# A change to a kernel

A Trainium2 kernel in Tile. Each change is traced through the code before it is run; then its result is given, and at the end why.

## The inputs

From the reference program:

~~~python
D_MODEL = 1024
BATCH = 1
SEQ = 512
DEPTH = 4
DEC_BATCH = 8
DEC_SEQ = 1
PAST_LEN = 512
PAGE_SIZE = 128
N_MIXERS = 3
N_A = (DEPTH + 2) // 3
N_B = (DEPTH + 1) // 3
N_C = DEPTH // 3
NSA_HEADS = 16
NSA_KV_HEADS = 4
NSA_GROUP = NSA_HEADS // NSA_KV_HEADS
HEAD_DIM = D_MODEL // NSA_HEADS
Q_WIDTH = NSA_HEADS * HEAD_DIM
KV_WIDTH = NSA_KV_HEADS * HEAD_DIM
NSA_IN = Q_WIDTH + 6 * KV_WIDTH + 3 * NSA_HEADS
CMP_LEN = 32
CMP_STRIDE = 16
SLC_BLOCK = 64
TOP_N = 16
WINDOW = 512
Q_BLOCK = 128
FORCE_BONUS = 1e3
ATTN_SCALE = HEAD_DIM ** -0.5
NEG_INF = -1e30
GMLP_WIDTH = D_MODEL
GMLP_GROUPS = 8
GMLP_GROUP_DIM = GMLP_WIDTH // GMLP_GROUPS
GMLP_CHUNK = 128
HGRN_EXPAND = 128
HGRN_HEADS = D_MODEL // HGRN_EXPAND
HGRN_DK = HGRN_EXPAND
HGRN_DV = D_MODEL // HGRN_HEADS
HGRN_WIDTH = HGRN_HEADS * HGRN_DK
HGRN_CHUNK = 64
FFN_HIDDEN = ((8 * D_MODEL + 3 * 256 - 1) // (3 * 256)) * 256
DEEPNORM_ALPHA = (2 * DEPTH) ** 0.25
DEEPNORM_BETA = (8 * DEPTH) ** -0.25
~~~

The reference program's inputs, by name, type and shape:

~~~text
x_prompt: float32 [1, 512, 1024]
x_sample: float32 [8, 1, 1024]
cache_cmp_kv: float32 [2, 40, 128, 2, 4, 64]
cache_slc_kv: float32 [2, 40, 128, 2, 4, 64]
cache_win_kv: float32 [2, 8, 512, 2, 4, 64]
state_hgrn: float32 [1, 8, 8, 128, 128]
page_table: int32 [8, 4]
ln_gain: float32 [4, 2, 1024]
ln_bias: float32 [4, 2, 1024]
ffn_w_in: float32 [4, 1024, 5632]
ffn_w_out: float32 [4, 2816, 1024]
nsa_w_in: float32 [2, 1024, 2608]
nsa_b_gate: float32 [2, 48]
nsa_w_cmp: float32 [2, 2, 32, 64, 64]
nsa_pe_cmp: float32 [2, 2, 32, 64]
nsa_w_out: float32 [2, 1024, 1024]
gmlp_w_in: float32 [1, 1024, 2048]
gmlp_b_in: float32 [1, 2048]
gmlp_ln_v: float32 [1, 2, 1024]
gmlp_w_sp: float32 [1, 8, 128, 128]
gmlp_b_sp: float32 [1, 8, 128]
gmlp_w_out: float32 [1, 1024, 1024]
hgrn_w_in: float32 [1, 1024, 4096]
hgrn_lb_logits: float32 [4, 1024]
hgrn_norm_gain: float32 [1, 128]
hgrn_w_out: float32 [1, 1024, 1024]
~~~

## The kernel

This version passes the check below. Parts that the changes do not touch are left out, as marked.

~~~python
from contextlib import ExitStack
import concourse.bass as bass
import concourse.tile as tile
from concourse import mybir
from concourse._compat import with_exitstack
FT = mybir.dt.float32
FR = mybir.dt.float32r
I32 = mybir.dt.int32
AF = mybir.ActivationFunctionType
OP = mybir.AluOpType
AX = mybir.AxisListType
DEPTH = 4
TP, TS = 512, 8
T = TP + TS
HS = ((0, 256), (256, 520))
ALPHA = (2 * DEPTH) ** 0.25
EPS = 1e-5
CH = (8, 7, 7)
NFF = sum(CH)
SLOTS = 38
WM, WV = 3, 0
HORD, HF, HW, BUILD, SW0, SWAIT, HRATE, EARLY = (0, 1, 2, 3), 6, 1, 3, 0, 8, 2, 6
LAG, PVLAG, DEFER = 2, 3, 1
RATE, RATE2, CRATE, STEPS = 4, 4, 1, 1
CWAIT, EWAIT, AHEAD = 8, 5, 5
LN_EXP, SIGMOID, GELU, SILU = 6, 2, 10, 18
def chain(*gs):
    for g in gs:
        yield from g
def alternate(*gs):
    live = list(gs)
    while live:
        for x in list(live):
            try:
                next(x)
                yield
            except StopIteration:
                live.remove(x)
def wait(n):
    for _ in range(n):
        yield
def step(g, n):
    for _ in range(n):
        next(g, None)
def run(g):
    for _ in g:
        pass
class Weights:
    def __init__(self, net):
        self.net, self.nc = net, net.nc
        self.src, self.raw, self.hl = [], {}, {}
        self.nd = self.ncv = 0
        self.rawn, self.ahead = 3, 2
        self.sub = (None, None)
    def plan(self, aps):
        i0 = len(self.src)
        self.src += aps
        return list(range(i0, len(self.src)))
    def dma(self):
        ap = self.src[self.nd]
        t = self.net.flat(FT)
        self.nc.sync.dma_start(t[:, :ap.shape[1]], ap)
        self.raw[self.nd] = t
        self.nd += 1
    def conv(self):
        i = self.ncv
        while self.nd <= i:
            self.dma()
        n = self.src[i].shape[1]
        r = self.raw.pop(i)
        h, l = self.net.flat(FR), self.net.flat(FR)
        c = (n // 256) * 128
        for a, b in ((0, c), (c, n)):
            self.nc.scalar.copy(h[:, a:b], r[:, a:b])
            (self.sub[a > 0] or self.nc.vector).tensor_sub(l[:, a:b], r[:, a:b], h[:, a:b].bitcast(FT))
        self.hl[i] = (h, l)
        self.ncv += 1
    def need(self, i):
        lim = min(len(self.src), i + 1 + self.ahead)
        while self.ncv < lim:
            self.conv()
        while self.nd < min(len(self.src), self.ncv + self.rawn):
            self.dma()
        return self.hl[i]
    def done(self, i):
        del self.hl[i]
class Split:
    def __init__(self, net):
        self.net, self.h, self.l = net, {}, {}
        self.pend = {}
    def pair(self, j):
        if j not in self.h:
            self.h[j], self.l[j] = self.net.slot(FR), self.net.slot(FR)
        return self.h[j], self.l[j]
    def put(self, k, c0, c1, src):
        h, l = self.pair(k // 2)
        self.net.split(h[:, k % 2, c0:c1], l[:, k % 2, c0:c1], src)
    def put2(self, j, c0, c1, src):
        h, l = self.pair(j)
        self.net.split(h[:, :, c0:c1], l[:, :, c0:c1], src)
    def get(self, k, c0, c1):
        for i in (c0, -k):
            if i in self.pend:
                run(self.pend.pop(i))
        return self.h[k // 2][:, k % 2, c0:c1], self.l[k // 2][:, k % 2, c0:c1]
class Net:
    def __init__(self, ctx, tc, a):
        self.tc, self.nc, self.a = tc, tc.nc, a
        self.cp = ctx.enter_context(tc.tile_pool(name="cp", bufs=1))
        self.gp = ctx.enter_context(tc.tile_pool(name="gp", bufs=SLOTS))
        self.sm = ctx.enter_context(tc.tile_pool(name="sm", bufs=2))
        self.pp = ctx.enter_context(tc.tile_pool(name="pp", bufs=8, space=bass.MemoryType.PSUM))
        self.W = Weights(self)
        self.x = self.cp.tile([128, 8, T], FT, name="x")
        self.X = Split(self)
        self.par = []
        self.tab, self.regs, self.later, self.bound = None, {}, [], None
    def ps(self):
        return self.pp.tile([128, 512], FT, name="ps", tag="ps")
    def slot(self, dt=FT):
        return self.gp.tile([128, 2, 528], dt, name="g", tag="g")
    def flat(self, dt=FT):
        return self.slot(dt).rearrange("p a b -> p (a b)")
    def small(self, name, n, bufs=1, dt=FT):
        return self.sm.tile([128, n], dt, name=name, tag=name, bufs=bufs)
    def row(self):
        return self.sm.tile([128, 264], FT, name="row", tag="row", bufs=8)
    def setup(self):
# ... lines 129 to 136 left out
        self.ones = self.cp.tile([128, 128], FT, name="ones")
        nc.gpsimd.memset(self.ones, 1.0 / 1024)
        self.ones8 = self.cp.tile([128, 128], FT, name="ones8")
        nc.gpsimd.memset(self.ones8, 1.0 / 128)
        self.eps = self.cp.tile([128, 1], FT, name="eps")
        nc.gpsimd.memset(self.eps, EPS)
        self.ident = self.cp.tile([128, 128], FT, name="ident")
        nc.scalar.dma_start(self.ident, a["ident"])
        gb = self.cp.tile([128, 9, 2, 8], FT, name="lngb")
        nc.scalar.dma_start(gb, a["ln_gb"])
        self.gb = gb
        self.gn = self.cp.tile([128, 9, 8], FT, name="lngn")
        nc.gpsimd.tensor_scalar(self.gn, gb[:, :, 0, :], -0.5, None, op0=OP.mult)
        self.ptt = self.cp.tile([1, 32], I32, name="ptt")
        nc.scalar.dma_start(self.ptt, a["page_table"].rearrange("a b -> (a b)")[None, :])
# ... lines 152 to 155 left out
        def rest():
            for j in range(4):
                self.X.put2(j, c, T, self.xpair(j, c, T))
                yield
        self.X.pend[c] = self.spawn(rest(), 0.5)
    def split(self, h, l, src):
        self.nc.scalar.copy(h, src)
        self.nc.vector.tensor_sub(l, src, h.bitcast(FT))
    def spawn(self, g, rate=1.0):
        self.par.append([g, rate, 0.0])
        return g
    def flush(self):
        while self.later:
            self.later.pop(0)()
    def tick(self):
        self.flush()
        for x in list(self.par):
            x[2] += x[1]
            while x[2] >= 1:
                x[2] -= 1
                try:
                    next(x[0])
                except StopIteration:
                    self.par.remove(x)
                    break
    def drain(self):
        while self.par:
            self.tick()
    def mm(self, unit, nk, R, half, ks=None, p=None):
        nc = self.nc
        H, L = self.W.need(unit)
# ... lines 187 to 190 left out
        for k in ks or range(nk):
# ... lines 192 to 196 left out
            if k % 2:
                self.tick()
        return p
    @staticmethod
    def order(n, first, last):
        o = [(i, 0) for i in range(first)] + [(i, 1) for i in range(first)]
        for i in range(first, n - last):
            o += [(i, 0), (i, 1)]
        return o + [(i, 0) for i in range(n - last, n)] + [(i, 1) for i in range(n - last, n)]
    def ln(self, cols, li, sums, pair, X=None, out=None, direct=False):
        nc = self.nc
        late = []
        def rest():
            l, x, h = late.pop(0)
            nc.vector.tensor_sub(l, x, h.bitcast(FT))
# ... lines 212 to 218 left out
        for j in range(4):
            xs = pair(j, c0, c1)
            if j % 2 == 0:
                sq.append(self.flat()[:, :4 * n].rearrange("p (b t) -> p b t", b=4))
            nc.vector.tensor_sub(xs, xs, pm[:, None, :n].to_broadcast([128, 2, n]))
            nc.scalar.activation(sq[-1][:, 2 * (j % 2):2 * (j % 2) + 2], xs, AF.Square)
            if j % 2:
                yield
        for j in range(2):
            if direct:
                q += [sq[j][:, i] for i in range(4)]
            else:
                q.append(self.row()[:, :n])
                nc.vector.tensor_reduce(q[-1], sq[j].rearrange("p b t -> p t b"), op=OP.add, axis=AX.X)
            yield
        yield from wait(WV)
        pv = self.ps()
        for i, r in enumerate(q):
            nc.tensor.matmul(pv[:, :n], self.ones, r, start=i == 0, stop=i == len(q) - 1)
        y = self.row()[:, :n]
        yield
        self.guess([y], [pv[:, :n]])
        yield
        self.newton([y], [pv[:, :n]])
        for j in range(4):
            xs = pair(j, c0, c1)
            nc.vector.tensor_mul(xs, xs, y[:, None, :].to_broadcast([128, 2, n]))
            hl = X.pair(j) if X is not None else None
            for k in (0, 1):
                g, b = (t[:, li, 2 * j + k:2 * j + k + 1] for t in (self.gn, self.gb[:, :, 1]))
                if X is not None:
                    nc.scalar.activation(hl[0][:, k, c0:c1], xs[:, k], AF.Identity, scale=g, bias=b)
                if X is None and k == 0:
                    nc.scalar.activation(xs[:, k], xs[:, k], AF.Identity, scale=g, bias=b)
                else:
                    nc.gpsimd.tensor_scalar(xs[:, k], xs[:, k], g, b, op0=OP.mult, op1=OP.add)
            if X is not None:
                late.append((hl[1][:, :, c0:c1], xs, hl[0][:, :, c0:c1]))
            elif out is not None:
                out(j, c0, c1, xs)
# ... lines 259 to 264 left out
    def table(self, i):
        nc = self.nc
        if self.tab != i:
            self.tab = i
            nc.scalar.add_instruction(mybir.InstLoadActFuncSet(
                act_func_set_id=i, name=nc.get_next_instruction_name(), engine=mybir.EngineType.Activation))
    def guess(self, ys, vs):
        self.table(LN_EXP)
        for y, v in zip(ys, vs):
            self.nc.scalar.activation(y, v, AF.Ln, bias=self.eps[:, 0:1])
        for y in ys:
            self.nc.scalar.activation(y, y, AF.Exp, scale=-0.5)
    def newton(self, ys, vs):
        nc = self.nc
        ws = [self.row()[:, :y.shape[1]] for y in ys]
        for w, y, v in zip(ws, ys, vs):
            nc.vector.scalar_tensor_tensor(w, v, EPS, y, op0=OP.add, op1=OP.mult)
        for w, y in zip(ws, ys):
            nc.vector.tensor_mul(w, w, y)
        for w, y in zip(ws, ys):
            nc.vector.scalar_tensor_tensor(y, w, -3.0, y, op0=OP.add, op1=OP.mult)
    def xpair(self, j, c0, c1):
        return self.x[:, 2 * j:2 * j + 2, c0:c1]
    def add_sum(self, sums, m, blk, prev, n):
        s = sums[:, :n]
        if m == 1:
            self.nc.gpsimd.tensor_add(s, prev, blk)
        elif m > 1:
            (self.nc.vector if m == 7 else self.nc.gpsimd).tensor_add(s, s, blk)
    def out_proj(self, units, nk, R, scale, li, first=0, last=7, final=False, early=0):
        nc = self.nc
        X = Split(self)
# ... lines 297 to 302 left out
        ps = [self.mm(units[m], nk, R, h, range(nk - 1)) for m, h in order[:early]]
        for i, (m, h) in enumerate(order):
# ... lines 305 to 312 left out
            if li is not None:
                self.add_sum(sums[h], m, xs, self.x[:, 0, c0:c1], n)
                if m == 7:
                    X.pend[c0] = self.spawn(self.ln((c0, c1), li, sums[h], self.xpair, None if final else X, out,
                                                    final and h == 1))
        if li is not None:
            self.X = X
    def plan_ffn(self, layer):
        a = self.a
        u, j0 = [], 0
        for n in CH:
            u.append(self.W.plan([a["ffn_in"][layer, j, s].rearrange("p k c -> p (k c)")
                                  for j in range(j0, j0 + n) for s in range(2)]))
            u.append(self.W.plan([a["ffn_out"][layer, m, :, j0:j0 + n].rearrange("p k c -> p (k c)")
                                  for m in range(8)]))
            j0 += n
        return u
    def ffn(self, layer, u):
        nc = self.nc
        X = self.X
        if layer == 1:
            self.spawn(self.bounds())
        for c, n in enumerate(CH):
# ... lines 336 to 348 left out
            self.out_proj(u[2 * c + 1], n, hid, ALPHA if c == 0 else None, 2 * layer + 1 if end else None,
                          final=end and layer == DEPTH - 1)
    def plan_gmlp(self, layer):
        a = self.a
        f = lambda ap: ap.rearrange("p k c -> p (k c)")
        self.gm = {}
        return (self.W.plan([f(a["gmlp_in"][m]) for m in list(range(8, 16)) + list(range(8))]),
                self.W.plan([f(a["gmlp_out"][m]) for m in range(8)]))
    def gmlp(self, layer, plan):
        nc, a = self.nc, self.a
        u_in, u_out = plan
        X = self.X
        bin_ = self.small("gbin", 16)
        nc.scalar.dma_start(bin_, a["gmlp_bin"])
        wT = self.flat()[:, :1024].rearrange("p (h t) -> p h t", h=8)
        nc.scalar.dma_start(wT, a["gmlp_spT"])
        bsp = self.flat()[:, :1024].rearrange("p (h t) -> p h t", h=8)
        nc.scalar.dma_start(bsp, a["gmlp_bsp"].to_broadcast([128, 8, 128]))
        w00 = self.small("w00", 8)
        nc.scalar.dma_start(w00, a["gmlp_sp00"].to_broadcast([128, 8]))
        nc.gpsimd.affine_select(wT, wT, pattern=[[0, 8], [1, 128]], base=0, channel_multiplier=-1,
                                compare_op=OP.is_ge, fill=0.0)
        V = [self.slot() for _ in range(4)]
        U = [self.slot() for _ in range(4)]
        O = Split(self)
        sums = [self.row() for h in range(2)]
        def vout(j, c0, c1, xs):
            if c1 == T:
                nc.sync.dma_start(a["gv"][:, 2 * j:2 * j + 2, :], xs[:, :, TP - c0:T - c0])
        vpair = lambda j, c0, c1: V[j][:, :, c0:c1]
        norms = []
        for m, h in self.order(8, 6, 2):
# ... lines 381 to 386 left out
            if m == 7:
                norms.append(self.spawn(self.ln(HS[h], 8, sums[h], vpair, out=vout)))
        ready = set()
        def spatial():
# ... lines 391 to 393 left out
            for g in range(9):
                if g < 8:
                    v = V[g // 2][:, g % 2]
                    pt = self.ps()
                    for c in range(4):
                        s = slice(c * 128, c * 128 + 128)
                        nc.tensor.transpose(pt[:, s], v[:, s], self.ident)
                    vw = self.slot()
                    vt, w = vw[:, 0], vw[:, 1, :520]
                    nc.scalar.copy(vt[:, :512], pt)
# ... lines 404 to 422 left out
        for m, h in self.order(8, 0, 0):
# ... lines 424 to 427 left out
            if h == 1:
                ready.add(m)
            if m == 2 and h == 0:
                sp = self.spawn(spatial())
        run(sp)
        self.out_proj(u_out, 8, O, ALPHA, 2 * layer)
    def plan_hgrn(self, layer):
        a = self.a
        f = lambda ap: ap.rearrange("p k c -> p (k c)")
        return (self.W.plan([f(a["hgrn_in"][8 * b + h]) for h in range(8) for b in HORD]),
                self.W.plan([f(a["hgrn_out"][m]) for m in range(8)]))
    def bounds(self):
# ... lines 440 to 462 left out
    def hgrn(self, layer, plan):
        nc, a = self.nc, self.a
        u_in, u_out = plan
        X = self.X
# ... lines 467 to 469 left out
        lb, oml = ht[:, 0], ht[:, 1]
        mask = self.flat()[:, :1024].rearrange("p (l t) -> p l t", l=8)
        nc.scalar.dma_start(mask, a["hmask"])
        mask = mask.bitcast(I32)
        m8 = self.small("m8", 8)
        for r in (0, 64):
            nc.scalar.dma_start(m8[r:r + 8], a["ident"][:8, :8])
        attn, qs = self.slot(), self.small("hqs", 104)
        nc.gpsimd.memset(attn, 0.0)
        nc.gpsimd.memset(qs, 0.0)
        zero = self.flat()
        nc.gpsimd.memset(zero, 0.0)
        vd, kT = self.flat(FR), self.small("hkt", 256, dt=FR)
        nc.gpsimd.tensor_copy(vd, zero)
        nc.gpsimd.tensor_copy(kT, zero[:, :256])
        vd = vd[:, :1024].rearrange("p (b t) -> p b t", b=8)
        O = Split(self)
        c4 = lambda ap: ap.rearrange("p (c t) -> p c t", c=4)
        sl = lambda c: slice(c * 128, c * 128 + 128)
        def sample(h, QK, FV, G, S0):
            yield from wait(SW0)
            pt = self.ps()
            nc.tensor.transpose(pt[:8, :128], QK[:, 1, 512:520], self.ident)
            nc.tensor.transpose(pt[:8, 128:256], FV[:, 1, 512:520], self.ident)
            nc.gpsimd.tensor_mul(S0, S0, FV[:, 0, 512:520, None].to_broadcast([128, 8, 128]))
            yield
            nc.scalar.copy(kT[:8], pt[:8, :256])
            nc.scalar.copy(kT[32:40, :128], pt[:8, :128])
            nc.scalar.copy(qs[:, :8], QK[:, 0, 512:520])
            nc.vector.tensor_sub(kT[64:72], pt[:8, :256], kT[:8].bitcast(FT))
            yield
            for r, s in ((64, 0), (32, 64), (0, 0)):
                nc.gpsimd.tensor_mul(vd[r:r + 8], m8[s:s + 8, :, None].to_broadcast([8, 8, 128]),
                                     kT[s:s + 8, None, 128:].bitcast(FT).to_broadcast([8, 8, 128]))
            yield from wait(SWAIT)
            for i in range(2):
                pp = self.ps()
                nc.tensor.matmul(pp, kT[:, :128], vd[:, 4 * i:4 * i + 4, :], start=True, stop=True)
                nc.vector.tensor_add(S0[:, 4 * i:4 * i + 4], S0[:, 4 * i:4 * i + 4], c4(pp))
                yield
            nc.sync.dma_start(a["hs"][:, h].rearrange("b k v -> k b v"), S0)
            yield
            ps = self.ps()
            for b in range(8):
                nc.tensor.matmul(ps[:, b:b + 96], S0[:, b], qs[:, b:b + 96], start=True, stop=True)
            yield
            nc.scalar.copy(G[:, 1, 512:520], ps[:, :8])
        def head(h, QK, FV, G, smp):
            f, v, sg, o = FV[:, 0], FV[:, 1], G[:, 0], G[:, 1]
            at = c4(attn[:, h % 2, :512])
            ZB = self.slot()
            B, off = [f[:, :512]], 0
            cur, P = {0: QK}, {}
            def build(i):
                x, y = self.slot(), cur[i - 1]
                cur[i] = x
                if i == 1:
                    nc.vector.tensor_mul(x[:, 0, :512], y[:, 0, :512], f[:, :512])
                    nc.scalar.copy(x[:, 1, :512], y[:, 1, :512])
                    return 0
                w = 2 ** (i - 2)
                n = 256 // w
                def halves(t, o0, s0):
                    ap = t[:, 0]
                    return bass.AP(tensor=ap.tensor, offset=ap.offset + o0,
                                   ap=[ap.ap[0], [s0, 2], [2 * w, n], [1, w]])
                b = B[-1].rearrange("p (n b) -> p b n", b=2)
                nc.vector.tensor_mul(halves(x, w, 528 - w), halves(y, w, 528 - w),
# ... lines 538 to 540 left out
                nc.vector.tensor_mul(nB, b[:, 0], b[:, 1])
                B.append(nB)
                return n
            def odd(ap, i):
                if i == 0:
                    return ap.rearrange("p c (n w) -> p c n w", n=1)
                return ap.rearrange("p c (n b w) -> p c n b w", b=2, w=2 ** (i - 1))[:, :, :, 1]
            def level(i):
                p = P[i] = self.ps()
                qk = cur[i]
                for c in range(4):
                    nc.tensor.matmul(p[:, sl(c)], qk[:, 1, sl(c)], qk[:, 0, sl(c)], start=True, stop=True)
            def put(i):
                out = odd(at, i)
                m = odd(mask[:, i:i + 1, :], i)[:, 0, None].to_broadcast(list(out.shape))
                nc.vector.copy_predicated(out, m, odd(c4(P.pop(i)), i))
# ... lines 557 to 569 left out
            qk = cur[8]
            pv, pk = self.ps(), self.ps()
            for c in range(4):
                nc.tensor.transpose(pv[:, sl(c)], v[:, sl(c)], self.ident)
            for c in range(4):
                nc.tensor.transpose(pk[:, sl(c)], qk[:, 1, sl(c)], self.ident)
            yield
            put(7)
            VK = self.slot()
            vt, kt = VK[:, 0], VK[:, 1]
            nc.scalar.copy(vt[:, :512], pv)
            nc.scalar.copy(kt[:, :512], pk)
            yield from wait(2)
# ... lines 583 to 586 left out
            Z = c4(ZB[:, 0, :512])
# ... lines 588 to 622 left out
        gen, tiles = None, {}
        for u, hf in self.order(32, HF, 0):
            h, m = divmod(u, 4)
            if h not in tiles:
                S0 = self.flat()[:, :1024].rearrange("p (b v) -> p b v", b=8)
                nc.gpsimd.dma_start(S0, a["hgrn_state"][:, h].rearrange("b k v -> k b v"))
                tiles[h] = self.slot(), self.slot(), self.slot(), S0
            QK, FV, G, S0 = tiles[h]
            c0, c1 = HS[hf]
# ... lines 632 to 656 left out
    def plan_nsa(self, layer):
        a, j = self.a, layer // 3
        f = lambda ap: ap.rearrange("p k c -> p (k c)")
        return (self.W.plan([f(a["nsa_in"][j, m]) for m in range(21)]),
                self.W.plan([f(a["nsa_out"][j, m]) for m in range(8)]))
    def page(self, i, dst, src):
        if i not in self.regs:
            self.regs[i] = self.nc.sync.value_load(self.ptt[0:1, i:i + 1], min_val=0, max_val=src.shape[0] - 1)
        self.nc.sync.dma_start(dst, src[bass.DynSlice(self.regs[i], 1)])
    def nsa(self, layer, plan):
        nc, a = self.nc, self.a
        u_in, u_out = plan
        lj = layer // 3
        X = self.X
# ... lines 671 to 680 left out
        WC = [self.flat()[:, :1024].rearrange("p (l c) -> p l c", l=8) for _ in range(2)]
        kcS = self.sm.tile([128, 2, 2, 9, 32], FT, name="kcS", tag="kcS", bufs=1)
        nc.gpsimd.memset(kcS, 0.0)
        zero = self.flat()
        nc.gpsimd.memset(zero, 0.0)
        KV, PTC2 = self.flat(FR), [self.slot(FR), self.slot(FR)]
        nc.vector.tensor_copy(KV, zero)
        for t in PTC2:
            nc.vector.tensor_copy(t.rearrange("p a b -> p (a b)"), zero)
        VC = KV[:, 512:1024].rearrange("p (g c) -> p g c", g=4)
        KN = self.sm.tile([128, 2, 2, 2, 8], FT, name="KN", tag="KN", bufs=1)
        Qd = self.sm.tile([128, 2, 8, 16], FT, name="Qd", tag="Qd", bufs=1)
        nc.gpsimd.memset(Qd, 0.0)
        gt = self.sm.tile([128, 4, 48], FT, name="gt", tag="gt", bufs=1)
        g3 = self.small("g3", 4)
        oT = [None] * 4
        c4 = lambda ap: ap.rearrange("p (c t) -> p c t", c=4)
        Q, K, V, F = {}, {}, {}, {}
        SG = self.slot()
        sg = SG[:, 0]
        def gates():
# ... lines 702 to 704 left out
            M = SG[:48, 1, :128].rearrange("p (b h) -> p b h", b=8)
# ... lines 706 to 713 left out
        def summaries(cm, n, b):
            cv = cm.rearrange("p n (v l j) -> p n v l j", v=2, l=8)
            for kv in range(2):
# ... lines 717 to 722 left out
                if b == 8:
                    nc.vector.tensor_add(pet[:, kv:kv + 1], p[:64, 128:129], t[:, 129:130])
                w = lambda ap, e: ap[:, :128].rearrange("p (g e c) -> p g e c", g=2, e=2)[:, :, e]
                for e in range(2):
                    nc.vector.scalar_tensor_tensor(kcS[64 * e:64 * e + 64, kv, :, b, :31], w(p[:64], e)[:, :, :31],
                                                   pet[:, kv:kv + 1], w(t, e)[:, :, 1:], op0=OP.add, op1=OP.add)
                yield
        def compress():
            yield from wait(12)
            cm = self.sm.tile([128, 17, 128], FT, name="cm", tag="cm", bufs=1)
# ... lines 733 to 750 left out
            for g in range(4):
                r, o = g % 2 * 64, 64 - g % 2 * 64
                kc = kcS[r:r + 64, 0, g // 2, 8, :31]
                H, L = KV[:, 64 * g:64 * g + 31], KV[:, 64 * g + 32:64 * g + 63]
# ... lines 755 to 768 left out
            for b in range(8):
                cm = self.sm.tile([128, 17, 128], FT, name="cm", tag="cm", bufs=1)
                for n in range(4):
                    self.page(4 * b + n, cm[:, n:16:4, :], a["cache_cmp"][lj])
                    yield
                yield from wait(CWAIT)
                yield from summaries(cm, 16, b)
            done.add("pages")
        def attend():
            D, pv, due = {}, [], []
            def defer(f):
                due.append([DEFER, f])
            def flush():
                for x in list(due):
                    if x[0] == 0:
                        x[1]()
                        due.remove(x)
                    x[0] -= 1
            def values(g):
                V[g] = self.slot(FR)
                for br in (1, 2):
                    p = self.ps()
                    kf = F.pop((g, br))
                    for b in range(4):
                        nc.tensor.transpose(p[:, b * 128:b * 128 + 128], kf[:, b * 128:b * 128 + 128], self.ident)
                    v = c4(V[g][:, br - 1, :512])
                    nc.scalar.copy(v[:, :, :64], c4(p)[:, :, 64:])
                    defer(lambda p=p, v=v: nc.vector.tensor_sub(v[:, :, 64:], c4(p)[:, :, 64:], v[:, :, :64].bitcast(FT)))
                    yield
            def scores_cmp(g, qb):
# ... lines 799 to 806 left out
                P = self.slot()
# ... lines 808 to 820 left out
                if qb == 0:
                    nc.vector.tensor_scalar(t[:, 4:8], t[:, 4:8], valid, None, op0=OP.mult)
                nc.vector.tensor_mul(z, z, t[:, 4:8, None].to_broadcast([128, 4, 32]))
                D[g, qb, 0] = z
                yield
            def scores(g, qb, br):
                q0, n = qb * 128, qb * 128 + 128
                nn = max(n, 256)
                kt = K[g, br]
                Ps = [self.slot(), self.slot()]
                st = self.small("nst", 8, bufs=4)
                for i in range(4):
                    p = self.ps()
                    q = Q[g, i // 2][:, i % 2, q0:n]
                    for s in range(2):
                        nc.tensor.matmul(p[:, :nn], q, kt[:, s, :nn], start=s == 0, stop=s == 1)
                    P = Ps[i // 2][:, i % 2, :n]
                    nc.vector.tensor_tensor_reduce(P, p[:, :n], tri[:, 512 - n:], 1.0, 3e38, OP.add, OP.min,
                                                   st[:, i:i + 1])
                    defer(lambda P=P, i=i: (self.table(LN_EXP), nc.scalar.activation(
                        P, P, AF.Exp, bias=st[:, i:i + 1], scale=-1.0, accum_out=st[:, 4 + i:5 + i])))
                    yield
                yield from wait(DEFER)
                nc.vector.reciprocal(st[:, 4:8], st[:, 4:8])
                nc.vector.tensor_mul(st[:, 4:8], st[:, 4:8], gt[:, qb, 16 * br + 4 * g:16 * br + 4 * g + 4])
                for i in range(4):
                    P = Ps[i // 2][:, i % 2, :n]
                    if i == 1:
                        nc.scalar.activation(P, P, AF.Copy, scale=st[:, 4 + i:5 + i])
                    else:
                        eng = nc.gpsimd if i == 0 else nc.vector
                        eng.tensor_scalar(P, P, st[:, 4 + i:5 + i], None, op0=OP.mult)
                D[g, qb, br] = Ps
                yield
            def mix(g, qb, br):
                Ps = D.pop((g, qb, br))
                if br == 0:
                    p, PTC = self.ps(), PTC2[qb % 2]
                    for i in range(4):
                        nc.tensor.transpose(p[:32, i * 128:i * 128 + 128], Ps[:, i], self.ident)
                    nc.scalar.copy(PTC[:32, 0, :512], p[:32])
                    defer(lambda p=p, PTC=PTC: nc.vector.tensor_sub(PTC[:32, 1, :512], p[:32],
                                                           PTC[:32, 0, :512].bitcast(FT)))
                    pv.append((VC[:, g], PTC, True, False, g, qb))
                    yield from products(PVLAG)
                    return
                for kb in range(qb + 1):
                    p = self.ps()
                    for i in range(4):
                        nc.tensor.transpose(p[:, i * 128:i * 128 + 128],
                                            Ps[i // 2][:, i % 2, kb * 128:kb * 128 + 128], self.ident)
                    PT = self.slot(FR)
                    nc.scalar.copy(PT[:, 0, :512], p)
                    defer(lambda p=p, PT=PT: nc.vector.tensor_sub(PT[:, 1, :512], p, PT[:, 0, :512].bitcast(FT)))
                    pv.append((V[g][:, br - 1, kb * 128:kb * 128 + 128], PT, False, br == 2 and kb == qb, g, qb))
                    yield from products(PVLAG)
            def products(lag):
                while len(pv) > lag:
                    v, PT, start, stop, g, qb = pv.pop(0)
                    if start:
                        D["o"] = self.ps()
                    o = D["o"]
                    for s in range(2):
                        nc.tensor.matmul(o, v, PT[:, s, :512], start=start and s == 0, stop=stop and s == 1)
                    if lag == 0:
                        yield
                    if stop:
                        yield
                        t = self.flat()[:64, :512]
                        nc.scalar.copy(t, o[64:])
                        w = lambda ap, e: ap.rearrange("p (i e t) -> p i e t", i=2, e=2)[:, :, e]
                        for e in range(2):
                            nc.vector.tensor_add(oT[g][64 * e:64 * e + 64, :, qb * 128:qb * 128 + 128],
                                                 w(o[:64], e), w(t, e))
                        if (g, qb) == (3, 1):
                            done.add("half")
                yield
            late = []
            for g, qb, br in [(g, qb, br) for g in range(4) for qb in range(4) for br in range(3)]:
                if qb == br == 0:
                    while g not in done or "prompt" not in done:
                        yield
                    oT[g] = self.slot()
                    late.append(values(g))
                late.append(mix(g, qb, br))
                cur = [scores(g, qb, br) if br else scores_cmp(g, qb)]
                while len(late) > LAG:
                    cur.append(late.pop(0))
                for _ in alternate(cur[0], chain(*cur[1:])):
                    flush()
                    yield
            for m in late + [wait(DEFER), products(0)]:
                for _ in m:
                    flush()
                    yield
        def sample():
            Qp = self.slot()[:, 0, :512].rearrange("p (v b c) -> p v b c", v=2, b=8)
            nc.gpsimd.memset(Qp, 0.0)
            for i in range(2):
                nc.vector.tensor_copy(Qp[:, :, i::2, 16 * i:16 * i + 16], Qd[:, :, i::2, :])
            O = self.ps()
            first = [True]
            def acc(out, l, r, stop=False):
                nc.tensor.matmul(out, l, r, start=first[0], stop=stop)
                first[0] = False
            def soft(P, n, br):
                st = self.small("sst", 4, bufs=2)
                nc.vector.tensor_reduce(st[:, 0:1], P[:, :n], op=OP.min, axis=AX.X)
                yield
                self.table(LN_EXP)
                nc.scalar.activation(P[:, :n], P[:, :n], AF.Exp, bias=st[:, 0:1], scale=-1.0, accum_out=st[:, 1:2])
                yield
                nc.vector.reciprocal(st[:, 1:2], st[:, 1:2])
                nc.vector.tensor_mul(st[:, 1:2], st[:, 1:2], g3[:, br:br + 1])
                nc.vector.tensor_scalar(P[:, :n], P[:, :n], st[:, 1:2], None, op0=OP.mult)
                yield
            def rows(br, v):
                ts = []
                for b in range(8 + AHEAD):
                    if b < 8:
                        t = self.flat()[:, :1024].rearrange("p (n c) -> p n c", n=4)
                        if br == 1:
                            for n in range(4):
                                self.page(4 * b + n, t[:, n, :], a["cache_slc"][lj, v])
                        else:
                            nc.sync.dma_start(t, a["cache_win"][lj, v, b])
                        ts.append(t)
                    if b >= AHEAD:
                        yield b - AHEAD, ts.pop(0)
            def begin(br):
                S = self.ps()
                for b, t in rows(br, 0):
                    kb = t.rearrange("p n (v c) -> p n v c", v=2)
                    r = b // 2 * 32
                    for v in range(2):
                        nc.tensor.matmul(S[r:r + 32], Qp[:, v, b], kb[:, :, v], start=b % 2 == 0 and v == 0,
                                         stop=b % 2 == 1 and v == 1)
                        yield
                Sn = self.ps()
                for v in range(2):
                    nc.tensor.matmul(Sn[:, :8], Qd[:, v].rearrange("p b h -> p (b h)"), KN[:, br - 1, 0, v],
                                     start=v == 0, stop=v == 1)
                for v in range(2):
                    nc.tensor.transpose(Sn[:8, 128 + 128 * v:256 + 128 * v], KN[:, br - 1, 1, v], self.ident)
                PP = self.slot()
                P, w = PP[:, 0], PP[:, 1]
                yield
                nc.scalar.copy(P[:, :512], S)
                yield
                if br == 2:
                    nc.vector.memset(P[:, 0:1], 1e30)
                nc.vector.tensor_mul(w[:, :8], Sn[:, :8], m8)
                nc.vector.tensor_reduce(P[:, 512:513], w[:, :8], op=OP.add, axis=AX.X)
                nc.vector.tensor_copy(w[:8, 16:272], Sn[:8, 128:384])
                yield from soft(P, 513, br)
                nc.vector.tensor_scalar(w[:, :8], m8, P[:, 512:513], None, op0=OP.mult)
                D[br] = P, w
                yield
            def end(br):
                P, w = D.pop(br)
                values = rows(br, 1)
                PT = self.flat()[:, :1024].rearrange("p (n b c) -> p n b c", n=4, b=8)
                nc.gpsimd.memset(PT, 0.0)
                p = self.ps()
                for n in range(4):
                    nc.tensor.transpose(p[:, n * 128:n * 128 + 128], P[:, n * 128:n * 128 + 128], self.ident)
                p2 = self.ps()
                nc.tensor.transpose(p2[:8, :128], w[:, :8], self.ident)
                yield
                pv = p.rearrange("p (m i h) -> p m i h", i=2, h=16)
                dv = PT.rearrange("p n (m i) c -> p (n m) i c", i=2)
                for i in range(2):
                    nc.vector.tensor_copy(dv[:, :, i, 16 * i:16 * i + 16], pv[:, :, i])
                nc.scalar.copy(w[:8, 272:400], p2[:8, :128])
                yield from wait(EWAIT)
                acc(O[:, :256], w[:8, 272:400], w[:8, 16:272])
                for b, vb in values:
                    r = b // 2 * 32
                    for n in range(4):
                        acc(O[r:r + 32, :256], PT[:, n, b], vb[:, n])
                        yield
            def comp():
                S = self.ps()
                for v in range(2):
                    nc.tensor.matmul(S[:, :256], Qd[:, v].rearrange("p b h -> p (b h)"), kcS[:, 0, v, :8],
                                     start=v == 0, stop=v == 1)
                p = self.ps()
                for n in range(2):
                    for v in range(2):
                        nc.tensor.transpose(p[:, n * 256 + v * 128:n * 256 + v * 128 + 128],
                                            kcS[:, 1, v, 4 * n:4 * n + 4], self.ident)
                PP, VT = self.slot(), self.slot()
                b8 = lambda ap: ap.rearrange("p (b c) -> p b c", b=8)
                e, P = b8(PP[:, 0, :256]), PP[:, 1, :32]
                m = m8[:, :, None].to_broadcast([128, 8, 32])
                yield
                nc.scalar.copy(VT[:, 0, :512], p)
                nc.vector.tensor_mul(e, b8(S[:, :256]), m)
                nc.vector.tensor_reduce(P, e.rearrange("p b c -> p c b"), op=OP.add, axis=AX.X)
                yield from soft(P, 31, 0)
                nc.vector.memset(P[:, 31:32], 0.0)
                nc.vector.tensor_mul(e, P[:, None, :].to_broadcast([128, 8, 32]), m)
                yield from wait(2)
                p = self.ps()
                for n in range(2):
                    nc.tensor.transpose(p[:, n * 128:n * 128 + 128], PP[:, 0, n * 128:n * 128 + 128], self.ident)
                yield
                nc.scalar.copy(VT[:, 1, :256], p[:, :256])
                yield
                D[0] = VT
            def comp_end():
                VT = D.pop(0)
                for n in range(2):
                    acc(O[:, :256], VT[:, 1, n * 128:n * 128 + 128], VT[:, 0, n * 256:n * 256 + 256], stop=n == 1)
                yield
            D = {}
            yield from begin(1)
            yield from begin(2)
            yield from end(1)
            while "pages" not in done:
                yield
            yield from comp()
            yield from end(2)
            yield from comp_end()
            e = self.flat()
            z = e[:, :256].rearrange("p (g d) -> p g d", g=4)
            nc.vector.tensor_mul(z, O[:, :256].rearrange("p (g d) -> p g d", g=4),
                                 gm[:, :, None].to_broadcast([128, 4, 64]))
            nc.vector.tensor_reduce(e[:, 256:320], z.rearrange("p g d -> p d g"), op=OP.add, axis=AX.X)
            yield from wait(2)
            p = self.ps()
            nc.tensor.transpose(p[:64, :128], e[:, 256:320], self.ident)
            yield
            pv = p[:64, :128].rearrange("p (b g i e) -> p g i e b", b=8, g=4, i=2)
            for g in range(4):
                for j in range(2):
                    nc.vector.tensor_copy(oT[g][64 * j:64 * j + 64, :, 512:520], pv[:, g, :, j])
            yield
        def evac(m, h, p):
            c0, c1 = HS[h]
            n = c1 - c0
            pn = min(c1, TP) - c0
            if m == 0:
                self.table(SIGMOID)
                nc.scalar.activation(sg[:, c0:c1], p[:, :n], AF.Sigmoid, bias=bgate[:, 0:1])
                if h == 1:
                    self.spawn(gates())
                return
            g, u = (m - 1, 0) if m < 5 else ((m - 5) // 4, (m - 5) % 4 + 1)
            r = g % 2 * 64
            if u < 3:
                if h == 0:
                    i = g % 2 if u == 0 else u - 1
                    if i == 0:
                        F["t"] = self.slot()
                    if u:
                        K[g, u] = self.slot(FR)
                    F["n", g, u] = F["t"][:, i]
                kf = F["n", g, u]
                nc.scalar.copy(kf[:, c0:c1], p[:, :n])
                if h == 1:
                    nc.scalar.dma_start(a["kv"][lj, u * 4 + g], kf[:, :520])
                    F[g, u] = F.pop(("n", g, u))
                if u:
                    H, L = K[g, u][:, 0], K[g, u][:, 1]
                    s = slice(c0, c0 + pn)
                    nc.scalar.copy(H[:64, s], p[:64, :pn])
                    def rest():
                        nc.vector.tensor_copy(H[64:, s], p[:64, :pn])
                        nc.vector.tensor_sub(L[:64, s], kf[:64, s], H[:64, s].bitcast(FT))
                        nc.vector.tensor_sub(L[64:, s], kf[:64, s], H[:64, s].bitcast(FT))
                        if h == 1:
                            for kv in range(2):
                                nc.vector.tensor_copy(KN[r:r + 64, u - 1, kv, g // 2],
                                                      kf[64 * kv:64 * kv + 64, 512:520])
                    self.later.append(rest)
            else:
                i = u - 3
                if h == 0:
                    Q[g, i] = self.slot(FR)
                q = Q[g, i]
                side = lambda e: slice(64 * e, 64 * e + 64)
                for e in range(2):
                    nc.scalar.activation(q[side(e), e, c0:c0 + pn], p[side(e), :pn], AF.Copy, scale=-0.125)
                def rest():
                    for e in range(2):
                        nc.vector.scalar_tensor_tensor(q[side(1 - e), e, c0:c0 + pn], p[side(e), :pn], -0.125,
                                                       q[side(e), e, c0:c0 + pn].bitcast(FT),
                                                       op0=OP.mult, op1=OP.subtract)
                        if h == 1:
                            nc.vector.tensor_scalar(Qd[r:r + 64, g // 2, :, 4 * g + 2 * i + e],
                                                    p[side(e), TP - c0:T - c0], -0.125, None, op0=OP.mult)
                    if h == 1 and i == 1:
                        done.add(g)
                self.later.append(rest)
        done = set()
        pet = self.small("pet", 2)[:64]
        cmp, att = self.spawn(compress(), CRATE), None
        for m, h in self.order(21, 6, 0):
            if m == 9 and h == 0:
                self.W.sub = (nc.gpsimd, nc.gpsimd)
                att = self.spawn(attend(), RATE)
            p = self.mm(u_in[m], 8, X, h)
# ... lines 1124 to 1131 left out
        O = Split(self)
        def put(half):
            c0, c1 = HS[half]
            for g in range(4):
                O.put2(g, c0, c1, oT[g][:, :, c0:c1])
            yield
        run(put(0))
        O.pend[HS[1][0]] = self.spawn(chain(alternate(att, fill), put(1)), RATE2)
# ... lines 1140 to 1143 left out
PHASES = [("nsa", 0), ("ffn", 0), ("gmlp", 1), ("ffn", 1), ("hgrn", 2), ("ffn", 2), ("nsa", 3), ("ffn", 3)]
@with_exitstack
def body(ctx, tc, a, phases=PHASES):
    net = Net(ctx, tc, a)
    ctx.enter_context(tc.manual_schedule())
    plans = [getattr(net, "plan_" + ph[0])(ph[1]) for ph in phases]
    net.setup()
    for ph, pl in zip(phases, plans):
        getattr(net, ph[0])(ph[1], pl)
    net.drain()
    if phases[-1] != PHASES[-1]:
        tc.nc.sync.dma_start(a["yT"], net.x)
def constants(np):
    p = np.arange(128)
    s, t = p[:, None], p[None]
    big = lambda m: np.where(m, 1e30, 0.0)
    levels = [s == t] + [(s // (2 * w) == t // (2 * w)) & (s % (2 * w) < w) & (t % (2 * w) >= w)
                         for w in (1, 2, 4, 8, 16, 32, 64)]
    c, q = np.arange(32)[None, None], np.arange(4)[None, :, None]
    cmp_mask = big((c == 31) | (16 * c + 31 > q * 128 + p[:, None, None])).reshape(128, 128)
    cst = [np.zeros((128, 384)), big(t > s), cmp_mask, s >= 31, s // 16 == np.arange(8)[None],
           s % 16 // 4 == np.arange(4)[None], s // 16 == np.arange(3)[None], s % 16 == np.arange(16)[None]]
    return {"ident": np.eye(128, dtype=np.float32), "hmask": np.stack(levels, 1).astype(np.float32),
            "nsa_cst": np.concatenate([x.astype(np.float32) for x in cst], 1)}
def arrange(np, i):
# ... lines 1169 to 1190 left out
    for g, br in [(g, 0) for g in range(4)] + [(g, br) for g in range(4) for br in (1, 2, 3)]:
        if br < 3:
            c = [1024 + ((br * 2 + kv) * 4 + g) * 64 for kv in range(2)]
            cols.append(np.concatenate([w[:, :, k:k + 64] for k in c], 2))
        else:
            cols += [w[:, :, k * 128:k * 128 + 128] for k in (2 * g, 2 * g + 1)]
# ... lines 1197 to 1206 left out
    def key_value(c):
        k, v = c[..., 0, :, :], c[..., 1, :, :]
        sh, nd = k.shape[:-3], len(k.shape) - 3
        k = k.reshape(sh + (128, 2, 2, 64)).transpose(tuple(range(nd)) + (nd + 2, nd + 3, nd + 1, nd))
        return np.stack([k.reshape(sh + (128, 256)), v.reshape(sh + (128, 256))], 1)
    o["cache_slc"] = key_value(i["cache_slc_kv"])
    o["cache_win"] = key_value(i["cache_win_kv"].reshape(na, TS, 4, 128, 2, 4, 64)).transpose(0, 1, 2, 4, 3, 5)
    o["page_table"] = i["page_table"]
    return {k: np.ascontiguousarray(v) for k, v in o.items()}
OUTS = {"yT": (128, 8, T), "kv": (2, 12, 128, T), "gv": (128, 8, TS), "hp": (8, 128, 128), "hs": (TS, 8, 128, 128)}
def results(r):
    y = r["yT"].transpose(2, 1, 0).reshape(T, 1024)
    kv = r["kv"].reshape(2, 3, 4, 2, 64, T).transpose(1, 0, 5, 3, 2, 4)
    pages = [x[:, :TP].reshape(2, 4, 128, 2, 4, 64) for x in kv[:2]]
    new = [x[:, TP:].reshape(2, TS, 1, 2, 4, 64) for x in kv]
    out = (y[:TP].reshape(1, TP, 1024), y[TP:].reshape(TS, 1, 1024), pages[0], new[0], pages[1], new[1],
           kv[2][:, :TP].reshape(2, 1, TP, 2, 4, 64), new[2],
           r["gv"].transpose(2, 1, 0).reshape(1, TS, 1, 1024), r["hp"].reshape(1, 1, 8, 128, 128),
           r["hs"].reshape(1, TS, 8, 128, 128))
    return out
def kernel(**inputs):
    import numpy as np
# ... lines 1229 to 1232 left out
    for name, x in arrays.items():
        args[name] = nc.dram_tensor(name, x.shape, mybir.dt.from_np(x.dtype), kind="ExternalInput").ap()
    for name, shape in OUTS.items():
        args[name] = nc.dram_tensor(name, shape, FT, kind="ExternalOutput").ap()
    with tile.TileContext(nc) as tc:
        body(tc, args)
    r = run_bass_kernel_spmd(nc, [arrays], core_ids=[0])
    return results({name: np.asarray(r.results[0][name]) for name in OUTS})
~~~

## The check

Each version is built for the chip and then run in the instruction-level simulator with its race detector on. The run must end, and the outputs must be finite and agree with the reference within bounds. A version can fail by a data race, a semaphore race, a deadlock, NaN or inf, wrong values, a read of memory that it has not written, or a refusal by the build. The simulator fills memory that was never written with NaN and refuses most reads of bytes that still belong to an earlier tile. Tile gives a tile its slot at its first write; tiles of one tag take their slots in the order in which the code first writes them, while other ready work may be reordered; a deadlock over slots is found when the kernel is built.

## Change 1, to the kernel above

~~~diff
--- before.py
+++ after.py
@@ -17,7 +17,7 @@
 EPS = 1e-5
 CH = (8, 7, 7)
 NFF = sum(CH)
-SLOTS = 38
+SLOTS = 39
 WM, WV = 3, 0
 HORD, HF, HW, BUILD, SW0, SWAIT, HRATE, EARLY = (0, 1, 2, 3), 6, 1, 3, 0, 8, 2, 6
 LAG, PVLAG, DEFER = 2, 3, 1
@@ -913,11 +913,15 @@
                 for _ in m:
                     flush()
                     yield
+        def own(ap, n):
+            return bass.AP(tensor=ap.tensor, offset=ap.offset, ap=[ap.ap[0], [1024, n], [128 + 16, 8], [1, 16]])
         def sample():
-            Qp = self.slot()[:, 0, :512].rearrange("p (v b c) -> p v b c", v=2, b=8)
-            nc.gpsimd.memset(Qp, 0.0)
-            for i in range(2):
-                nc.vector.tensor_copy(Qp[:, :, i::2, 16 * i:16 * i + 16], Qd[:, :, i::2, :])
+            Qp = []
+            for v in range(2):
+                q = self.flat()
+                nc.gpsimd.memset(q, 0.0)
+                nc.vector.tensor_copy(own(q, 1)[:, 0], Qd[:, v])
+                Qp.append(q[:, :1024].rearrange("p (b c) -> p b c", b=8))
             O = self.ps()
             first = [True]
             def acc(out, l, r, stop=False):
@@ -951,10 +955,8 @@
                 S = self.ps()
                 for b, t in rows(br, 0):
                     kb = t.rearrange("p n (v c) -> p n v c", v=2)
-                    r = b // 2 * 32
                     for v in range(2):
-                        nc.tensor.matmul(S[r:r + 32], Qp[:, v, b], kb[:, :, v], start=b % 2 == 0 and v == 0,
-                                         stop=b % 2 == 1 and v == 1)
+                        nc.tensor.matmul(S, Qp[v][:, b], kb[:, :, v], start=b == v == 0, stop=b == 7 and v == 1)
                         yield
                 Sn = self.ps()
                 for v in range(2):
@@ -979,25 +981,24 @@
             def end(br):
                 P, w = D.pop(br)
                 values = rows(br, 1)
-                PT = self.flat()[:, :1024].rearrange("p (n b c) -> p n b c", n=4, b=8)
-                nc.gpsimd.memset(PT, 0.0)
+                PT = [self.flat() for _ in range(4)]
+                for t in PT:
+                    nc.gpsimd.memset(t, 0.0)
                 p = self.ps()
                 for n in range(4):
                     nc.tensor.transpose(p[:, n * 128:n * 128 + 128], P[:, n * 128:n * 128 + 128], self.ident)
                 p2 = self.ps()
                 nc.tensor.transpose(p2[:8, :128], w[:, :8], self.ident)
                 yield
-                pv = p.rearrange("p (m i h) -> p m i h", i=2, h=16)
-                dv = PT.rearrange("p n (m i) c -> p (n m) i c", i=2)
-                for i in range(2):
-                    nc.vector.tensor_copy(dv[:, :, i, 16 * i:16 * i + 16], pv[:, :, i])
+                for n in range(4):
+                    nc.vector.tensor_copy(own(PT[n], 1)[:, 0], p[:, n * 128:n * 128 + 128].rearrange(
+                        "p (b h) -> p b h", b=8))
                 nc.scalar.copy(w[:8, 272:400], p2[:8, :128])
                 yield from wait(EWAIT)
                 acc(O[:, :256], w[:8, 272:400], w[:8, 16:272])
                 for b, vb in values:
-                    r = b // 2 * 32
                     for n in range(4):
-                        acc(O[r:r + 32, :256], PT[:, n, b], vb[:, n])
+                        acc(O[:, :256], PT[n][:, 128 * b:128 * b + 128], vb[:, n])
                         yield
             def comp():
                 S = self.ps()
~~~

### Trace

1. The hunks in order.
 - `SLOTS` goes 38 -> 39: pool `gp`, tag `g`, tiles `[128, 2, 528]` of 4 bytes.
 - A new helper `own(ap, n)` builds a hand-written access pattern. `Qp` changes from half of one slot, 32 columns per sample, to a list of two flat tiles, 128 columns per sample.
 - `begin`: the score matmuls write all of `S` instead of `S[r:r+32]`; the start and stop flags change.
 - `end`: `PT` changes from one slot to four; the memsets and the copies out of PSUM bank `p` change; `acc` writes `O[:, :256]` instead of `O[r:r+32, :256]`.

2. Space. One slot is 2*528*4 = 4224 bytes per partition, so 39 slots take 164736.
 - Printed `cp` tiles: `x` 8*520*4 = 16640; `ones`, `ones8`, `ident` 1536; `gb` 576; `gn` 288; `ptt` 128; `eps` 32 padded. That is 19200.
 - Printed `sm` tiles: `row` 8*264*4 = 8448; `cm` 17*128*4 = 8704; `kcS` 4608; `KN` 256; `Qd` 1024; `gt` 768; `hqs` 416; `hkt` 1024; `gbin`, `w00`, `m8`, `pet`, `g3`, `nst`, `sst` about 400. That is 25648.
 - The sum is 209584 against about 208 KiB, which leaves about 3400 bytes. The Trainium skill's SBUF page gives about 208 KiB usable after the descriptor scratch.
 - Some tiles are in left-out lines (`bounds` and the head of `nsa`). The `nsa_cst` array has 672 columns, or 2688 bytes; it would fit a flat slot, and as its own tile it would still leave about 700 bytes. The total cannot be closed, but nothing printed exceeds the limit.

3. The reach of `own`. The pattern is `[ap.ap[0], [1024, n], [128 + 16, 8], [1, 16]]` with n = 1, then `[:, 0]`.
 - b = 0 covers elements 0..15, b = 3 covers 432..447, b = 7 covers 1008..1023. A flat tile has 1056 elements.
 - Does a later dimension step to another partition? The step of 144 is below the row of 1056, and partitions come from `ap.ap[0]`, so the pattern is legal. `halves` builds its pattern in the same form, from a tile's own tensor and offset.

4. `Qp` contents. `nc.gpsimd.memset(q, 0.0)` fills all 1056 columns, then `nc.vector.tensor_copy(own(q, 1)[:, 0], Qd[:, v])` copies shape [128, 8, 16] from [128, 8, 16].
 - After `q[:, :1024].rearrange("p (b c) -> p b c", b=8)`, block b spans 128b..128b+127 and its nonzero columns are 128b + 16b + h, that is local columns 16b..16b+15.
 - The memset and the copy run on two engines over the same tile; Tile tracks that write-after-write and generates the wait. No column that PE later reads is unwritten.

5. Score matmuls. `nc.tensor.matmul(S, Qp[v][:, b], kb[:, :, v], start=b == v == 0, stop=b == 7 and v == 1)`.
 - lhsT is [128, 128] and rhs is [128, 4, 128], so N = 512 fp32 and the output is one full bank.
 - `b == v == 0` is true only when both are 0. The first instruction clears the bits on all four quadrants of the bank and writes every column.
 - (0,1) adds to rows 0..15 and adds zeros elsewhere; b = 4 adds rows 64..79; (7,1) adds rows 112..127.
 - Old row placement: r = b // 2 * 32 plus 16 * (b % 2) plus h = 16b + h. The rows are identical. Zeros times finite keys leave sums unchanged.
 - Does another start hit this bank mid-group? `S` has its own PSUM tile, and two live tiles never share a bank. The group stays intact across yields.

6. Probability transposes. `p[:, n*128 : n*128+128]` holds key position on partitions and row 16b + h on columns. Its rearrangement `"p (b h) -> p b h", b=8` gives h = 16.
 - The destination `own(PT[n], 1)[:, 0]` puts sample b at column 144b + h, so block `128 * b:128 * b + 128` has nonzero columns 16b..16b+15.
 - VectorE takes one PSUM input and writes fp32 to SBUF, which is legal. The four memsets cover each whole flat tile before the copies.

7. `acc(O[:, :256], PT[n][:, 128 * b:128 * b + 128], vb[:, n])`. `vb[:, n]` is [128, 256]; the output is [128, 256].
 - The first `acc` of `end(1)` is `w[:8, 272:400]` by `w[:8, 16:272]` with `first[0]` True: it covers all 128 rows and 256 columns.
 - Each of the 32 later trips adds to rows 16b..16b+15 and adds zero elsewhere. `comp_end` stops at n = 1. The former column tile at r received the same rows, so the final mask by `gm` reads the same numbers.
 - A full-height output can no longer be split across column tiles; that costs time, not values.

8. Removed code: `r` in both loops has no reader left, and `pv` and `dv` in `end` were read only by the removed copy. The `pv` of the final block of `sample` is assigned there itself. No wait or yield disappears; `wait(EWAIT)` still stands.

9. Slot lifetimes, since tiles are first written in code order and a tile is freed only after its last access. AHEAD = 5 means `rows` holds 6 tiles.
 - Old `begin(2)`: `Qp` 1, rows 6, PP of branch 1 and PP of branch 2: 9 at the most. New: 10.
 - Old `end(1)` after its first `acc`: `D[2]` 1, `PT` 1, rows 6: 8. New: 1 + 4 + 6 = 11. `Qp` has its last read in `begin(2)`, so it is free by then.
 - `end(2)`: VT 1, `PT` 1 -> 4, rows 6: 8 -> 11.
 - The local peak rises from 9 to 11, while the pool gains one slot.

10. Is the missing slot met elsewhere at the same time? While `sample` runs, `attend` may hold for g = 3: K 2, Q 2, V 1, `oT` 4, KV and `PTC2` 3, score tiles up to about 6, `PT` up to 4. Weights hold 2 * 3 + 3 = 9 at the defaults of `Weights`, if each unit is used up before the next, and `O` takes 8 once `put(0)` runs.
 - Adding all of these figures with 9 for `sample` gives 48, above the 38 that passes. So these figures do not all hold at once, and their sum proves nothing in either direction.
 - The meeting point depends on how `fill` is started, which stands in left-out lines, as does the `out_proj` order. A shortfall of one slot would be a cycle found at build. It needs the old peak to lie within `end` at full use, or within one slot of it.
 - Placement helps: `end` follows both `begin` calls, when `attend` is further on and fewer K, Q and V tiles are left.

11. Weighing. The arithmetic, flags, rows and bounds all agree with the old version; the space sum fits on what is printed. The riskiest change is the four `PT` slots in `end`, with `SLOTS = 39` as the only cover. No printed line fills the pool at that point, yet none proves slack. A build-time deadlock over slots is the main rival, and an SBUF overflow is a smaller one. The forecast is a pass by a modest margin, the riskiest new access being the `own(PT[n], 1)` write, closed by `[128 + 16, 8]` ending at 1023 of 1056.

Verdict before the run: it passes the check (chance of passing: 62 in 100).

### Result

The version deadlocked.

~~~text
DeadlockException: Deadlock detected!
Tile g_4607 (needed by I-4613, InstCustomDveAnt from kernel.py::838) is waiting for a slot of tag 'g' (without tag= or offset=, a tile's tag is its name) of pool 'gp' (bufs=39); all of that tag's slots are held by g_125, g_127, g_1845, g_2839, g_3014, g_3268, g_3597, g_3719, g_3720, g_3725, g_3756, g_3814, g_4026, g_4350, g_4400, g_4401, g_4402, g_4403, g_4426, g_4427, g_4473, g_4478, g_4483, g_4517, g_4523, g_4546, g_4552, g_4553, g_4556, g_4557, g_4560, g_4561, g_4564, g_4565, g_4570, g_4571, g_4576, g_4595, g_945.
Tile ps_4656 (needed by I-4657, InstMatmult from kernel.py::836) is waiting for a slot of tag 'ps' (without tag= or offset=, a tile's tag is its name) of pool 'pp' (bufs=8); all of that tag's slots are held by ps_3830, ps_4578, ps_4590, ps_4597, ps_4610, ps_4616, ps_4633, ps_4639.
If the tiles on a line above must be live at the same time, raise bufs= for their tag or give some of them another tag.
  line 1238, in kernel: with tile.TileContext(nc) as tc:
~~~

## Trying a fix

All 39 slots of tag `g` are held when g_4607, a score tile written at line 838 in `scores`, needs one. The eight `ps` banks on the second line follow: that DVE read has to free one. The consecutive g_4400 to g_4403 are likely `PT = [self.flat() for _ in range(4)]`. At full use `end(1)` holds `D[2]`, four `PT` and six row tiles, 11 slots, against 8 before; `end(2)` likewise has `VT` in place of `D[2]`. `SLOTS` rose by one only. `Qp` also costs one more, but only until `begin(2)` ends. This repair holds `end` to 9. Another slot takes 4224 bytes where step 2 leaves about 3400. The transposed probabilities fit the dead `P`; one full-height `PT`, two samples at a time, then suffices.

~~~diff
--- before.py
+++ after.py
@@ -982,7 +982,6 @@
                 P, w = D.pop(br)
                 values = rows(br, 1)
-                PT = [self.flat() for _ in range(4)]
-                for t in PT:
-                    nc.gpsimd.memset(t, 0.0)
+                PT = self.flat()[:, :1024].rearrange("p (e n c) -> p e n c", e=2, n=4)
+                nc.gpsimd.memset(PT, 0.0)
                 p = self.ps()
                 for n in range(4):
@@ -991,7 +990,13 @@
                 nc.tensor.transpose(p2[:8, :128], w[:, :8], self.ident)
                 yield
-                for n in range(4):
-                    nc.vector.tensor_copy(own(PT[n], 1)[:, 0], p[:, n * 128:n * 128 + 128].rearrange(
-                        "p (b h) -> p b h", b=8))
+                nc.vector.tensor_copy(P[:, :512], p)
+                pv = P[:, :512].rearrange("p (n b h) -> p n b h", n=4, b=8)
+                def lay(b):
+                    t = PT[:, b % 2]
+                    if b > 1:
+                        nc.vector.memset(t[:, :, 16 * b - 32:16 * b - 16], 0.0)
+                    nc.vector.tensor_copy(t[:, :, 16 * b:16 * b + 16], pv[:, :, b])
+                lay(0)
+                lay(1)
                 nc.scalar.copy(w[:8, 272:400], p2[:8, :128])
                 yield from wait(EWAIT)
@@ -999,6 +1004,8 @@
                 for b, vb in values:
                     for n in range(4):
-                        acc(O[:, :256], PT[n][:, 128 * b:128 * b + 128], vb[:, n])
+                        acc(O[:, :256], PT[:, b % 2, n], vb[:, n])
                         yield
+                    if b < 6:
+                        lay(b + 2)
             def comp():
                 S = self.ps()
~~~

`end` now holds `D[2]` or `VT`, its own `PP`, one `PT` and six rows: 9 slots, one above the version that passed with 38, as `begin` is. Matmuls stay full-height, and SBUF use does not grow. `lay(b + 2)` clears 16 columns and writes the next 16 after the reads of sample b; Tile orders those accesses. The new risk is VectorE waiting on TensorE inside the loop, but each wait points back in code order. Chance of passing: 88 in 100.

The patched version passed the check.

The run confirms that one `PT` and the kept `PP` fit the 39 slots with values within bounds; the patched version was not run on a chip. The patch cures the fault. It gives up having all eight samples laid out before the loop: two are ready at a time. The forecast's "writes the next 16" is false: `lay(b + 2)` clears columns from 16b and writes from 16b + 32. No run tested `Qp` alone.

## Why change 1 failed

The rule, from the message: tiles live at once must fit the `bufs` of their tag, and the growth in demand must fit the spare slots plus the growth of `bufs`. Before the change the 32 columns per sample let four key blocks of eight samples fit 1024 columns of a single slot, so `end` peaked at 8 and fitted the pool of 38.

On a chip. The build stops while the instructions are being ordered, so no program exists and nothing reaches a chip.

The trace in hindsight. Steps 9 and 10 reached the place and closed it wrongly. Step 9 put the old peak at 9 by counting "PP of branch 1 and PP of branch 2" together with six rows. In `begin`, `PP = self.slot()` follows the whole `rows` loop, so the six rows meet only one PP. The old peak is 8, the new `begin(2)` peak is 9, and the growth to 11 is three, not two.

Even with the trace's own figures, growth of two stood against one added slot. Step 10 then relied on "`end` follows both `begin` calls, when `attend` is further on and fewer K, Q and V tiles are left", which no step counted. Step 11 wrote "No printed line fills the pool at that point, yet none proves slack" and still forecast a pass.

The printed code offered the test: `PT` 1 to 4, rows unchanged at 6, `SLOTS` plus one. For change 1 to pass, the kernel before it needed at least two spare slots at that point, and none was shown. Steps 3 to 7, on values and bounds, hold up against the code. The overflow risk in step 2 did not come about: the patched version passes with `SLOTS` at 39.

To carry over. When a change adds tiles to a pool or keeps its tiles live longer, compare the growth of tiles live at once with the growth of `bufs`, with prefetched tiles such as those of `AHEAD` included. If demand grows by more than the pool, treat a slot deadlock as the leading forecast unless spare slots are actually counted.
